# A change to a kernel

A Trainium2 kernel in Tile. Each change is traced through the code before it is run; then its result is given, and at the end why.

## The inputs

From the reference program:

~~~python
D_MODEL = 1024
BATCH = 1
SEQ = 1024
DEPTH = 1
GRID_W = 64
CTX_LEN = 256
N_MIXERS = 2
N_MOD = 6
NORM_EPS = 1e-6
NA_HEADS = 16
NA_HEAD_DIM = D_MODEL // NA_HEADS
NA_WIN_H = 8
NA_WIN_W = 16
HY_FILTER_WIDTH = 64
HY_EMB_DIM = 33
HY_BANDS = (HY_EMB_DIM - 1) // 2
HY_SHORT_WIDTH = 3
HY_DECAY_TARGET = 1e-2
HY_SHORT_DECAY_PCT = 0.3
HY_LONG_DECAY_PCT = 1.5
D_FF = 2816
FFN_CONV_WIDTH = 3
kernel_name = 'hybrid_na_hyena_diffusion_block'
~~~

The reference program's inputs, by name, type and shape:

~~~text
x: float32 [1, 1024, 1024]
c: float32 [1, 1024]
ctx: float32 [1, 256, 1024]
c_ctx: float32 [1024]
l0_w_mod: float32 [1024, 6144]
l0_b_mod: float32 [6144]
l0_norm1: float32 [1024]
l0_norm2: float32 [1024]
l0_na_w_qkv: float32 [1024, 3072]
l0_na_q_gain: float32 [64]
l0_na_k_gain: float32 [64]
l0_na_rpb: float32 [16, 15, 31]
l0_na_w_o: float32 [1024, 1024]
l0_ffn_w_up: float32 [1024, 5632]
l0_ffn_conv_w: float32 [3, 2816]
l0_ffn_conv_b: float32 [2816]
l0_ffn_w_down: float32 [2816, 1024]
l1_w_mod: float32 [1024, 6144]
l1_b_mod: float32 [6144]
l1_norm1: float32 [1024]
l1_norm2: float32 [1024]
l1_hy_w_in: float32 [1024, 3072]
l1_hy_b_in: float32 [3072]
l1_hy_short_w: float32 [3, 3072]
l1_hy_short_b: float32 [3072]
l1_hy_f_w1: float32 [33, 64]
l1_hy_f_b1: float32 [64]
l1_hy_f_w2: float32 [64, 64]
l1_hy_f_b2: float32 [64]
l1_hy_f_w3: float32 [64, 64]
l1_hy_f_b3: float32 [64]
l1_hy_f_wout: float32 [64, 2048]
l1_hy_f_freq: float32 [64]
l1_hy_d_bias: float32 [1024]
l1_hy_w_out: float32 [1024, 1024]
l1_hy_b_out: float32 [1024]
l1_ffn_w_up: float32 [1024, 5632]
l1_ffn_conv_w: float32 [3, 2816]
l1_ffn_conv_b: float32 [2816]
l1_ffn_w_down: float32 [2816, 1024]
~~~

## The kernel

This version passes the check below. Parts that the changes do not touch are left out, as marked.

~~~python
from contextlib import ExitStack
import numpy as np
import concourse.bass as bass
import concourse.tile as tile
from concourse import mybir
from concourse.masks import make_identity
from concourse._compat import with_exitstack
F32 = mybir.dt.float32
F32R = mybir.dt.float32r
AF = mybir.ActivationFunctionType
ALU = mybir.AluOpType
AX = mybir.AxisListType
PSUM = bass.MemoryType.PSUM
DRAM = bass.MemoryType.DRAM
P = 128
D = 1024
KC = D // P
SEQ = 1024
CTX = 256
ROWS, COLS = 16, 64
NB = 8
WH, WW = 8, 16
HEADS = 16
DH = 64
NPAIR = HEADS // 2
DFF = 2816
NF = DFF // P
EPS = 1e-6
SCALE = DH ** -0.5
NT = NB + CTX // P
TORD = [NB, NB + 1] + list(range(NB))
BIG = 1e30
HALF = 512
MW = 256
AHEAD = 1
# ... lines 36 to 41 stand in the diff
    nc = tc.nc
    PE, ACT, DVE, POOL, SP = nc.tensor, nc.scalar, nc.vector, nc.gpsimd, nc.sync
    def pool(name, bufs=1, space=None, side=None):
        kw = {}
        if space is not None:
            kw["space"] = space
        if side is not None:
            kw["side"] = side
        if space is not DRAM:
            kw["reuse_waits"] = "tile"
        return tc.tile_pool(name=name, bufs=bufs, **kw)
    def f(ap):
        return ap.bitcast(F32)
    xv = x.rearrange("(r b j) d -> b r j d", r=ROWS, b=NB, j=8)
    ov = out.rearrange("(r b j) d -> b r j d", r=ROWS, b=NB, j=8)
    const = ctx.enter_context(pool("const"))
    dram = ctx.enter_context(pool("dram", space=DRAM))
    ident = const.tile([P, P], F32, name="ident")
    make_identity(nc, ident)
    ones = const.tile([P, 1], F32, name="ones")
    POOL.memset(ones, 1.0)
    mhalf = const.tile([P, 4], F32, name="mhalf")
    POOL.memset(mhalf, -0.5)
    cc_sb = const.tile([P, KC, 2], F32, name="cc_sb")
    SP.dma_start(out=cc_sb, in_=cc)
    cs = const.tile([P, KC, 2], F32, name="cs")
    ACT.activation(cs, cc_sb, AF.Exp, scale=-1.0)
    DVE.tensor_scalar(cs, cs, 1.0, None, ALU.add)
    DVE.reciprocal(cs, cs)
    DVE.tensor_tensor(cs, cs, cc_sb, ALU.mult)
    c4 = const.tile([P, KC, 2, 2], F32R, name="c4")
    DVE.tensor_copy(c4[:, :, 0, :], cs)
    DVE.tensor_tensor(c4[:, :, 1, :], cs, f(c4[:, :, 0, :]), ALU.subtract)
    s1 = const.tile([P, KC, 2], F32, name="s1")
    b1 = const.tile([P, KC, 2], F32, name="b1")
    s2 = const.tile([P, KC], F32, name="s2")
# ... lines 78 to 88 stand in the diff
        htl[t] = slot(order[2 * i + 1], f"htl{t}", shape=(P, KC, P))
    wm = w_mod.rearrange("(k p) n -> p k n", p=P)
    wpool = ExitStack()
    wsb = wpool.enter_context(pool("wsb", side="right"))
    pstack = ctx.enter_context(ExitStack())
    ps = pstack.enter_context(pool("ps", space=PSUM))
    wq = {}
    wraw = {}
    def fetch_w(p, k):
        wraw[p, k] = wsb.tile([P, 3 * P], F32, tag="w", bufs=WB, name=f"wraw{p}_{k}")
        SP.dma_start(out=wraw[p, k], in_=w_qkv[p, k])
    def prep_w(p, k, raw=None):
        if raw is None:
            raw = wraw.pop((p, k))
        wh = wsb.tile([P, 3 * P], F32R, tag="w", bufs=WB, name=f"wh{p}_{k}")
        wl = wsb.tile([P, 3 * P], F32R, tag="w", bufs=WB, name=f"wl{p}_{k}")
        ACT.activation(wh, raw, AF.Copy)
        POOL.tensor_tensor(wl, raw, f(wh), ALU.subtract)
        wq[p, k] = (wh, wl)
    def norm_rows(t, sq, ss):
        ACT.activation(sq, t, AF.Square, accum_out=ss)
        DVE.tensor_scalar(ss, ss, 1.0 / D, EPS, ALU.mult, ALU.add)
        POOL.tensor_tensor(ss, ss, mhalf[:, 0:1], ALU.pow)
    att = ExitStack()
    sa = att.enter_context(pool("sa"))
    xin = {}
    def load_x(t):
        xt = sa.tile([P, D], F32, tag="pt", bufs=4, name=f"xt{t}")
        if t < NB:
            SP.dma_start(out=xt, in_=xv[t])
        else:
            SP.dma_start(out=xt, in_=ctxt[(t - NB) * P:(t - NB + 1) * P, :])
        xin[t] = xt
    def stats_x(t):
        ss = const.tile([P, 1], F32, tag="ss", bufs=3, name=f"ss{t}")
        norm_rows(xin[t], htl[t].rearrange("p a b -> p (a b)"), ss)
        DVE.tensor_scalar(xin[t], xin[t], ss, None, ALU.mult)
    def transpose_x(t):
        for g in range(2):
            pt = ps.tile([P, 4, P], F32, tag="tr", bufs=3, name=f"pt{t}_{g}")
            for k in range(4):
                PE.transpose(pt[:, k, :], xin[t][:, (4 * g + k) * P:(4 * g + k + 1) * P], ident)
            v = sa.tile([P, 4, P], F32, tag="p", bufs=4, name=f"hv{t}_{g}")
            j = 0 if t < NB else 1
            for k in range(4):
                kk = 4 * g + k
                sc, sh = s1[:, kk, j:j + 1], b1[:, kk, j:j + 1]
                if g == 0:
                    DVE.tensor_scalar(v[:, k, :], pt[:, k, :], sc, sh, ALU.mult, ALU.add)
                else:
                    ACT.activation(v[:, k, :], pt[:, k, :], AF.Identity, bias=sh, scale=sc)
            hh = hth[t][:, 4 * g:4 * g + 4, :]
            ACT.activation(hh, v, AF.Copy)
            (DVE if g == 0 else POOL).tensor_tensor(htl[t][:, 4 * g:4 * g + 4, :], v, f(hh), ALU.subtract)
    with pool("sm") as sm:
        segs = [1024, 1536, 0, 512]
        MB = 6
        mraw = {}
        def load_m(i):
            si, k2 = divmod(i, 4)
            mraw[i] = sm.tile([P, 2, HALF], F32, tag="mraw", bufs=MB, name=f"mraw{i}")
            SP.dma_start(out=mraw[i], in_=wm[:, 2 * k2:2 * k2 + 2, segs[si]:segs[si] + HALF])
        def load_w(i):
            raw = sm.tile([P, 2, 3 * P], F32, tag="wr0", bufs=4, name=f"wr0_{i}")
            SP.dma_start(out=raw, in_=w_qkv[0, 2 * i:2 * i + 2].rearrange("k p n -> p k n"))
            for k in range(2):
                prep_w(0, 2 * i + k, raw[:, k, :])
# ... lines 156 to 158 left out
        SP.dma_start(out=comb_sb, in_=comb)
        bcol = const.tile([P, 48], F32, name="bcol")
        SP.dma_start(out=bcol, in_=b_col)
        n1c = const.tile([P, KC], F32, name="n1c")
        SP.dma_start(out=n1c, in_=n1)
        n2c = const.tile([P, KC], F32, name="n2c")
        SP.dma_start(out=n2c, in_=n2)
        gain_sb = const.tile([P, 2], F32, name="gain_sb")
        SP.dma_start(out=gain_sb, in_=gains)
        cw = const.tile([P, NF, 3], F32, name="cw")
        SP.dma_start(out=cw, in_=conv_w)
        cb = const.tile([P, NF], F32, name="cb")
        SP.dma_start(out=cb, in_=conv_b)
        qg = const.tile([P, 1], F32, name="qg")
        DVE.tensor_scalar(qg, gain_sb[:, 0:1], -SCALE, None, ALU.mult)
# ... lines 174 to 176 left out
        pc = ps.tile([P, 2, KC, 2], F32, tag="po", bufs=1, name="pc")
        for si in range(4):
            pm = ps.tile([4, HALF], F32, tag="pq", bufs=2, name=f"pm{si}")
            for k2 in range(4):
                i = 4 * si + k2
                mh = sm.tile([P, 2, HALF], F32R, tag="mh", bufs=2, name=f"mh{i}")
                ml = sm.tile([P, 2, HALF], F32R, tag="ml", bufs=2, name=f"ml{i}")
                ACT.activation(mh, mraw[i], AF.Copy)
                DVE.tensor_tensor(ml, mraw[i], f(mh), ALU.subtract)
# ... lines 186 to 193 left out
                for k in range(2):
                    kk = 2 * k2 + k
                    lw = c4[:, kk, :, :].rearrange("p a b -> p (a b)")
                    PE.matmul(pm, lw, mh[:, k, :], start=(kk == 0), stop=False)
                    PE.matmul(pm, lw, ml[:, k, :], start=False, stop=(kk == KC - 1))
                if i in (13, 14):
                    stats_x(TORD[i - 13])
            row = sm.tile([4, HALF], F32, tag="mrow", bufs=1, name=f"mrow{si}")
            ACT.activation(row, pm, AF.Copy)
            for k in range(4):
                PE.matmul(pc[:, si // 2, 4 * (si % 2) + k, :], row[:, k * P:(k + 1) * P], comb_sb, start=True,
                          stop=True)
            if si == 1:
                DVE.tensor_tensor(s1, pc[:, 0], bcol[:, 8:16].unsqueeze(2).broadcast_to([P, KC, 2]), ALU.add)
                DVE.scalar_tensor_tensor(s1, s1, 1.0, n1c.unsqueeze(2).broadcast_to([P, KC, 2]), ALU.add, ALU.mult)
            if si == 3:
                DVE.tensor_tensor(b1, pc[:, 1], bcol[:, 0:8].unsqueeze(2).broadcast_to([P, KC, 2]), ALU.add)
        load_w(2)
        load_w(3)
    sb = att.enter_context(pool("att"))
    mi = sb.tile([P, 3 * P], F32, name="mi")
    SP.dma_start(out=mi, in_=mask_i)
    mr = sb.tile([P, ROWS], F32, name="mr")
    SP.dma_start(out=mr, in_=mask_r)
    bias = sb.tile([P, 5, 2 * P], F32, name="bias")
    POOL.memset(bias[:, 0, :], 0.0)
    pth, ptl = [], []
    def make_pt():
        for i in range(2):
            for l in (pth, ptl):
                l.append(sa.tile([P, 6, 2, P], F32R, tag="pt", bufs=4, name=f"pt{i}_{len(ptl)}"))
                POOL.memset(f(l[i][:, 0, 1, :]), 0.0)
                POOL.memset(f(l[i][:, 3, 0, :]), 0.0)
# ... lines 227 to 229 left out
    def qkv_gen(p):
        late = []
        for t in TORD:
            c0 = 0 if t < NB else P
            pq = ps.tile([P, 3 * P], F32, tag="pq", bufs=2, name=f"pq{p}_{t}")
            for k in range(KC):
                wh, wl = wq[p, k]
                PE.matmul(pq[:, c0:], hth[t][:, k, :], wh[:, c0:], start=(k == 0), stop=False)
                yield 1
                PE.matmul(pq[:, c0:], hth[t][:, k, :], wl[:, c0:], start=False, stop=False)
                yield 1
                PE.matmul(pq[:, c0:], htl[t][:, k, :], wh[:, c0:], start=False, stop=(k == KC - 1))
                if p + 1 == NPAIR and k == 0 and t in (2, 3, 4, 5):
                    wo_prep(t - 2)
# ... lines 244 to 246 left out
                if t == TORD[-1] and p + 1 < NPAIR:
                    prep_w(p + 1, k)
                    if k + WB - 16 < KC:
                        fetch_w(p + 1, k + WB - 16)
                yield 1
                if k == 3 and late:
                    for x in k_stack(p, late.pop()):
                        yield x
            n = (2 * P - c0) // DH
            sq = sb.tile([P, 4, DH], F32, tag="qsq", bufs=1, name=f"qsq{p}_{t}")
            ss = sb.tile([P, 4], F32, tag="qss", bufs=3, name=f"qss{p}_{t}")
            ACT.activation(sq[:, 4 - n:, :], pq[:, c0:2 * P].rearrange("p (h d) -> p h d", d=DH), AF.Square)
            DVE.tensor_reduce(ss[:, 4 - n:], sq[:, 4 - n:, :], axis=AX.X, op=ALU.add)
            DVE.tensor_scalar(ss[:, 4 - n:], ss[:, 4 - n:], 1.0 / DH, EPS, ALU.mult, ALU.add)
            POOL.tensor_tensor(ss[:, 4 - n:], ss[:, 4 - n:], mhalf[:, 4 - n:], ALU.pow)
            for h in range(2):
                v = sb.tile([P, 2, DH], F32R, tag="v", bufs=23, name=f"v{p}_{h}_{t}")
                pv = pq[:, 2 * P + h * DH:2 * P + (h + 1) * DH]
                ACT.activation(v[:, 0, :], pv, AF.Copy)
                DVE.tensor_tensor(v[:, 1, :], pv, f(v[:, 0, :]), ALU.subtract)
                vt[p, h, t] = v
                if t < NB:
                    q = sb.tile([P, 2, DH], F32, tag="q", bufs=14, name=f"q{p}_{h}_{t}")
                    DVE.tensor_tensor(q, pq[:, h * DH:(h + 1) * DH].unsqueeze(1).broadcast_to([P, 2, DH]),
                                      ss[:, h:h + 1].unsqueeze(2).broadcast_to([P, 2, DH]), ALU.mult)
                    qd[p, h, t] = q
            g, i = t // 2, t % 2
            if i == 0:
                kn[p, g] = sb.tile([P, 2, P], F32, tag="kn", bufs=2, name=f"kn{p}_{g}")
            DVE.tensor_tensor(kn[p, g][:, i, :].rearrange("p (h d) -> p h d", d=DH),
                              pq[:, P:2 * P].rearrange("p (h d) -> p h d", d=DH),
                              ss[:, 2:4].unsqueeze(2).broadcast_to([P, 2, DH]), ALU.mult)
            if t == TORD[0]:
                for h in range(2):
                    kst[p, h] = sb.tile([P, NT * P], F32R, tag="k", bufs=4, name=f"k{p}_{h}")
            if i == 1:
                late.append(g)
        for x in k_stack(p, late.pop()):
            yield x
    def k_stack(p, g):
        pt = ps.tile([P, 2, P], F32, tag="tr", bufs=3, name=f"kt{p}_{g}")
        for m in range(2):
            PE.transpose(pt[:, m, :], kn[p, g][:, m, :], ident)
        yield 2
        kdone.add((p, g))
        for h in range(2):
# ... lines 293 to 295 left out
            ACT.activation(ks[a:b], pt[a:b], AF.Copy, scale=kg[a:b])
            DVE.scalar_tensor_tensor(ks[o:o + DH], pt[a:b], kg[a:b], f(ks[a:b]), ALU.mult, ALU.subtract)
    def build_bias(hd):
        rt = sb.tile([P, 3, P], F32, tag="rpb", bufs=1, name=f"rpb{hd}")
        SP.dma_start(out=rt, in_=rpb_t[hd])
        m4 = mr.unsqueeze(2).broadcast_to([P, ROWS, 8])
        def part(i, j0):
            for j in range(2):
                POOL.tensor_tensor(bias[:, i, j * P:(j + 1) * P].rearrange("p (r c) -> p r c", c=8), m4,
                                   rt[:, j0 + j, :].rearrange("p (r c) -> p r c", c=8), ALU.subtract)
        part(3, 1)
        POOL.tensor_tensor(bias[:, 1:3, :].rearrange("p a b -> p (a b)")[:, :3 * P], mi,
                           rt.rearrange("p a b -> p (a b)"), ALU.subtract)
        part(4, 0)
    qst, pn, ctr = {}, {}, {}
    def stage_a(p, h, u):
        pt = ps.tile([P, 2, P], F32, tag="tr", bufs=3, name=f"qt{p}_{h}_{u}")
        for i in range(2):
            PE.transpose(pt[:, i, :], qd[p, h, 2 * u + i].rearrange("p a b -> p (a b)"), ident)
        qh = sb.tile([P, 2, P], F32R, tag="qh", bufs=2, name=f"qh{p}_{h}_{u}")
        ql = sb.tile([P, 2, P], F32R, tag="ql", bufs=2, name=f"ql{p}_{h}_{u}")
        ACT.activation(qh, pt, AF.Copy, scale=qg)
        DVE.scalar_tensor_tensor(ql, pt, qg, f(qh), ALU.mult, ALU.subtract)
        qst[p, h, u] = (qh, ql)
    def stage_b(p, h, t):
        qh, ql = qst[p, h, t // 2]
        lo, hi = max(t - 1, 0), min(t + 2, NB)
        nl = (hi - lo) * P
        s = ps.tile([P, 1024], F32, tag="s", bufs=1, name=f"s{p}_{h}_{t}")
        k = kst[p, h]
        for i, qq in enumerate((qh, ql)):
            PE.matmul(s[:, HALF:HALF + nl], qq[:, t % 2, :], k[:, lo * P:hi * P], start=(i == 0), stop=(i == 1))
            PE.matmul(s[:, HALF - CTX:HALF], qq[:, t % 2, :], k[:, SEQ:SEQ + CTX], start=(i == 0), stop=(i == 1))
        n = CTX + nl
        w = sa.tile([P, 640], F32, tag="p", bufs=4, name=f"p{p}_{h}_{t}")
        m = sb.tile([P, 3], F32, tag="m", bufs=4, name=f"m{p}_{h}_{t}")
        src, dst = s[:, CTX:CTX + n], w[:, :n]
        if t == 0 or t == NB - 1:
            e = 3 if t == 0 else 4
            bb = bias[:, 0:e + 1:e, :]
            src, dst = (a.rearrange("p (a b) -> p a b", b=CTX) for a in (src, dst))
        else:
            bb = bias.rearrange("p a b -> p (a b)")[:, :n]
        DVE.tensor_tensor_reduce(out=dst, in0=src, in1=bb, scale=1.0, scalar=3e38, op0=ALU.add, op1=ALU.min,
                                 accum_out=m[:, 0:1])
        ACT.activation(w[:, :n], w[:, :n], AF.Exp, bias=m[:, 0:1], scale=-1.0, accum_out=m[:, 1:2])
        DVE.reciprocal(m[:, 2:3], m[:, 1:2])
        POOL.tensor_tensor(w[:, :n], w[:, :n], m[:, 2:3].broadcast_to([P, n]), ALU.mult)
        pn[p, h, t] = w
    def stage_c(p, h, t):
        u, i = t // 2, t % 2
        lo, hi = max(t - 1, 0), min(t + 2, NB)
        nb = hi - lo
        b0 = lo - (2 * u - 1)
        w = pn.pop((p, h, t))
        th, tl = pth[u % 2], ptl[u % 2]
        pl = ps.tile([P, 3, P], F32, tag="tr", bufs=3, name=f"pl{p}_{h}_{t}")
        for j in range(nb):
            PE.transpose(pl[:, j, :], w[:, CTX + j * P:CTX + (j + 1) * P], ident)
        if i == 0:
            ctr[0] = ps.tile([P, 2, 2, P], F32, tag="tr", bufs=3, name=f"pc{p}_{h}_{u}")
        pc = ctr[0]
        for j in range(2):
            PE.transpose(pc[:, j, i, :], w[:, j * P:(j + 1) * P], ident)
        dh, dl = th[:, b0:b0 + nb, i, :], tl[:, b0:b0 + nb, i, :]
        ACT.activation(dh, pl[:, :nb, :], AF.Copy)
        DVE.tensor_tensor(dl, pl[:, :nb, :], f(dh), ALU.subtract)
        if i == 1:
            ACT.activation(th[:, 4:6], pc, AF.Copy)
            DVE.tensor_tensor(tl[:, 4:6], pc, f(th[:, 4:6]), ALU.subtract)
    def stage_d(p, h, u):
        th, tl = pth[u % 2], ptl[u % 2]
        po = ps.tile([P, 2 * P], F32, tag="po", bufs=1, name=f"po{p}_{h}_{u}")
        blks = [(j, 2 * u - 1 + j) for j in range(4) if 0 <= 2 * u - 1 + j < NB] + [(4, NB), (5, NB + 1)]
        for m, (j, kb) in enumerate(blks):
            v = vt[p, h, kb].rearrange("p a b -> p (a b)")
            PE.matmul(po, v, th[:, j].rearrange("p a b -> p (a b)"), start=(m == 0), stop=False)
            PE.matmul(po, v, tl[:, j].rearrange("p a b -> p (a b)"), start=False, stop=(m == len(blks) - 1))
        a, b = h * DH, (h + 1) * DH
        o = DH - a
        tmp = sb.tile([P, 2 * P], F32, tag="ot", bufs=1, name=f"ot{p}_{h}_{u}")
        res = sb.tile([P, 2 * P], F32, tag="or", bufs=2, name=f"or{p}_{h}_{u}")
        ACT.activation(tmp[a:b], po[o:o + DH], AF.Copy)
        DVE.tensor_tensor(res[a:b], po[a:b], tmp[a:b], ALU.add)
        SP.dma_start(out=o_dram[p, a:b, u * 2 * P:(u + 1) * 2 * P], in_=res[a:b])
    def mod_gen():
        order = [2, 3, 4, 5]
        for sgi in order:
            for hf in range(D // MW):
                s0 = sgi * D + hf * MW
                acc = sb.tile([P, MW], F32, tag="macc", bufs=1, name=f"macc{s0}")
                for k in range(KC):
                    raw = sb.tile([P, MW], F32, tag="mraw", bufs=2, name=f"mr{s0}_{k}")
                    SP.dma_start(out=raw, in_=wm[:, k, s0:s0 + MW])
                    if k == 0:
                        DVE.tensor_scalar(acc, raw, cs[:, k, 0:1], None, ALU.mult)
                    else:
                        DVE.scalar_tensor_tensor(acc, raw, cs[:, k, 0:1], acc, ALU.mult, ALU.add)
                    yield
                nk = MW // P
                if sgi in (2, 5):
                    pm = ps.tile([P, MW], F32, tag="tr", bufs=3, name=f"pmr{s0}")
                    br = sb.tile([1, MW], F32, tag="or", bufs=2, name=f"br{s0}")
                    SP.dma_start(out=br, in_=b_row[:, s0:s0 + MW])
                    PE.matmul(pm[0:1, :], ones, acc, start=True, stop=True)
                    DVE.tensor_tensor(br, pm[0:1, :], br, ALU.add)
                    gi = 0 if sgi == 2 else 1
                    SP.dma_start(out=g_dram[gi:gi + 1, hf * MW:(hf + 1) * MW], in_=br)
                else:
                    pm = ps.tile([P, nk], F32, tag="tr", bufs=3, name=f"pmc{s0}")
                    for k in range(nk):
                        PE.matmul(pm[:, k:k + 1], acc[:, k * P:(k + 1) * P], ones, start=True, stop=True)
                    dst = (b2 if sgi == 3 else s2)[:, nk * hf:nk * (hf + 1)]
                    DVE.tensor_tensor(dst, pm, bcol[:, sgi * 8 + nk * hf:sgi * 8 + nk * (hf + 1)], ALU.add)
                    if sgi == 4:
# ... lines 411 to 417 stand in the diff
            g1b.append(slot("gb", "g1b", F32))
            SP.dma_start(out=g1b[0], in_=g_dram[0:1, :].broadcast_to([P, D]))
        raw = slot("t4", f"wor{p}", F32)
        SP.dma_start(out=raw, in_=w_o[p * P:(p + 1) * P, :])
# ... lines 422 to 429 stand in the diff
        wo.append((wh, wl))
    def wo_part(t, half):
        raw = slot("r4", f"oraw{half}_{t}", F32, (P, HP, P))
        SP.dma_start(out=raw, in_=o_dram[half * HP:(half + 1) * HP, :, t * P:(t + 1) * P].rearrange("a p n -> p a n"))
        ohl = slot("t4", f"ohl{half}_{t}", shape=(P, 2, HP, P))
        oh, ol = ohl[:, 0], ohl[:, 1]
        ACT.activation(oh, raw, AF.Copy)
        DVE.tensor_tensor(ol, raw, f(oh), ALU.subtract)
        for hf in range(2):
            c = slice(hf * HALF, (hf + 1) * HALF)
            py = ps.tile([P, HALF], F32, tag="pq", bufs=2, name=f"py{half}_{t}_{hf}")
            for i in range(HP):
                wh, wl = wo[half * HP + i]
                PE.matmul(py, oh[:, i, :], wh[:, c], start=(i == 0), stop=False)
                PE.matmul(py, oh[:, i, :], wl[:, c], start=False, stop=False)
                PE.matmul(py, ol[:, i, :], wh[:, c], start=False, stop=(i == HP - 1))
# ... lines 446 to 458 stand in the diff
    fill = qkv_gen(0)
    load_x(TORD[3])
    stats_x(TORD[2])
    for i, t in enumerate(TORD):
        transpose_x(t)
        if i + 4 < NT:
            load_x(TORD[i + 4])
        if i + 3 < NT:
            stats_x(TORD[i + 3])
        if i >= AHEAD:
            while (0, 1, TORD[i - AHEAD]) not in vt:
                next(fill)
    make_pt()
    def filler(n):
        while n > 0:
            c = next(fill, None)
            if c is None:
                return
            n -= c
    def need(p, h, t):
        while (p, h, min(t + 1, NB - 1)) not in vt or (p, min(t + 1, NB - 1) // 2) not in kdone:
            filler(1)
    build_bias(0)
    need(0, 0, 1)
    stage_a(0, 0, 0)
    ns = len(steps)
    for si in range(ns + 4):
        if si < ns:
            p, h, t = steps[si]
            need(p, h, t)
            if h == 0 and t == 5:
                filler(10 ** 6)
                fill = qkv_gen(p + 1) if p + 1 < NPAIR else wo_first()
            stage_b(p, h, t)
            if t == NB - 1 and 2 * p + h + 1 < HEADS:
                build_bias(2 * p + h + 1)
        if si + 1 < ns and steps[si + 1][2] % 2 == 0:
            p, h, t = steps[si + 1]
            need(p, h, t)
            stage_a(p, h, t // 2)
        filler(6)
        if 0 <= si - 2 < ns:
            stage_c(*steps[si - 2])
        filler(5)
        if 0 <= si - 3 < ns and steps[si - 3][2] % 2 == 1:
            p, h, t = steps[si - 3]
            stage_d(p, h, t // 2)
        filler(5)
        next(mg, None)
        if si % 4:
            next(mg, None)
    for _ in mg:
        pass
    filler(10 ** 6)
# ... lines 513 to 540 stand in the diff
                kk = 4 * g + k
                if g == 0:
                    DVE.tensor_scalar(v[:, kk, :], pt[:, k, :], s2[:, kk:kk + 1], b2[:, kk:kk + 1], ALU.mult, ALU.add)
# ... lines 544 to 587 stand in the diff
            DVE.scalar_tensor_tensor(o, i, w, o, ALU.mult, ALU.add)
        tap(y8[:, :, 1:], g8[:, :, :7], w0)
        tap(y8[:, R:, 0:1], g8[:, :-R, 7:8], w0)
        tap(y8[:, 1:R, 0:1], g8[:, (NB - 1) * R:NB * R - 1, 7:8], w0)
        tap(y8[:, :, :7], g8[:, :, 1:], w2)
# ... lines 593 to 633 stand in the diff
    g = {k: np.asarray(v) for k, v in inputs.items()}
    ca = np.ascontiguousarray
    def col(v):
        return ca(v.reshape(-1, P).T)
    r, j = np.meshgrid(np.arange(ROWS), np.arange(8), indexing="ij")
    r, j = r.reshape(-1), j.reshape(-1)
    dr = r[None, :] - r[:, None]
    dc = np.stack([8 * b + j[None, :] - j[:, None] for b in (-1, 0, 1)], 1)
    r0 = np.clip(r - WH // 2, 0, ROWS - WH)
    okr = (np.arange(ROWS)[None, :] >= r0[:, None]) & (np.arange(ROWS)[None, :] < r0[:, None] + WH)
    okc = (dc >= -(WW // 2)) & (dc < WW // 2)
    ok = okr[:, r][:, None, :] & okc
    mask_i = np.where(ok, 0.0, BIG).astype(np.float32).reshape(P, 3 * P)
    mask_r = np.where(okr, 0.0, BIG).astype(np.float32)
    ir = np.clip(dr + WH - 1, 0, 2 * WH - 2)[:, None, :]
    ic = np.clip(dc + WW - 1, 0, 2 * WW - 2)
    rpb_t = ca(g["l0_na_rpb"][:, ir, ic])
    wq = g["l0_na_w_qkv"].reshape(KC, P, 3, NPAIR, P).transpose(3, 0, 1, 2, 4).reshape(NPAIR, KC, P, 3 * P)
    wu = g["l0_ffn_w_up"].reshape(KC, P, 2, NF, P).transpose(2, 3, 1, 0, 4)
    cc = np.stack([g["c"].reshape(-1), g["c_ctx"].reshape(-1)], -1).reshape(KC, P, 2).transpose(1, 0, 2)
    gains = np.stack([np.tile(g["l0_na_q_gain"], 2), np.tile(g["l0_na_k_gain"], 2)], -1)
    arrays = dict(
        x=g["x"].reshape(SEQ, D), ctxt=g["ctx"].reshape(CTX, D), cc=cc, w_mod=g["l0_w_mod"],
        b_col=col(g["l0_b_mod"]), b_row=g["l0_b_mod"].reshape(1, -1), n1=col(g["l0_norm1"]), n2=col(g["l0_norm2"]),
        w_qkv=wq, gains=gains, rpb_t=rpb_t, mask_i=mask_i, mask_r=mask_r, w_o=g["l0_na_w_o"], w_up=wu,
        conv_w=g["l0_ffn_conv_w"].reshape(3, NF, P).transpose(2, 1, 0), conv_b=col(g["l0_ffn_conv_b"]),
        w_down=g["l0_ffn_w_down"], comb=np.array([[1, 0], [0, 1], [1, 0], [0, 1]], np.float32))
    nc = _bacc.Bacc("TRN2", target_bir_lowering=False, num_devices=1)
    feeds, args = {}, {}
    for name, a in arrays.items():
        feeds[f"in_{name}_dram"] = ca(a)
        args[name] = nc.dram_tensor(f"in_{name}_dram", a.shape, mybir.dt.from_np(a.dtype), kind="ExternalInput").ap()
    args["out"] = nc.dram_tensor("out_0_dram", (SEQ, D), F32, kind="ExternalOutput").ap()
    with tile.TileContext(nc, schedule_with_timeline_sim=True) as tc:
        block_kernel(tc, **args)
    r = _run(nc, [feeds], core_ids=[0])
    return r.results[0]["out_0_dram"].reshape(1, SEQ, D)
~~~

## The check

Each version is built for the chip and then run in the instruction-level simulator with its race detector on. The run must end, and the outputs must be finite and agree with the reference within bounds. A version can fail by a data race, a semaphore race, a deadlock, NaN or inf, wrong values, a read of memory that it has not written, or a refusal by the build. The simulator fills memory that was never written with NaN and refuses most reads of bytes that still belong to an earlier tile. Tile gives a tile its slot at its first write; tiles of one tag take their slots in the order in which the code first writes them, while other ready work may be reordered; a deadlock over slots is found when the kernel is built.

## Change 1, to the kernel above

~~~diff
--- before.py
+++ after.py
@@ -36,6 +36,13 @@
 WB = 20
 FT = -2
 WS = 512
+TP = [0, 4, 1, 5, 2, 6, 3, 7]
+GROUPS = [2, 3, 3, 3]
+LA, LB = 3, 2
+DA, DB = (2, 1, 7), (2, 1, 7)
+UA = 6
+WORD = (1, 2, 6, 5, 7, 3, 4)
+DORD = (2, 1, 5, 6, 3, 7, 4)
 @with_exitstack
 def block_kernel(ctx, tc, x, ctxt, cc, w_mod, b_col, b_row, n1, n2, w_qkv, gains, rpb_t, mask_i, mask_r, w_o,
                  w_up, conv_w, conv_b, w_down, comb, out):
@@ -78,11 +85,13 @@
     b2 = const.tile([P, KC], F32, name="b2")
     o_dram = dram.tile([NPAIR, P, SEQ], F32, name="o_dram")
     g_dram = dram.tile([2, D], F32, name="g_dram")
+    x1_dram = dram.tile([NB, P, D], F32, name="x1_dram")
+    act_dram = dram.tile([NF // 2, P, 7, HALF], F32, name="act_dram")
     big = ctx.enter_context(pool("big", side="right"))
-    SLOTS = dict(gb=1, t4=2, wa=8, r4=1, rh=4, rl=4)
+    SLOTS = dict(gb=1, t4=2, wa=6, wx=2, r4=1, rh=4, rl=4)
     def slot(tag, name, dt=F32R, shape=(P, D)):
         return big.tile(list(shape), dt, tag=tag, bufs=SLOTS[tag], name=name)
-    order = ["gb", "t4", "t4"] + ["wa"] * 8 + ["r4"] + ["rh"] * 4 + ["rl"] * 4
+    order = ["gb", "t4", "t4"] + ["wa"] * 6 + ["wx"] * 2 + ["r4"] + ["rh"] * 4 + ["rl"] * 4
     hth, htl = {}, {}
     for i, t in enumerate(TORD):
         hth[t] = slot(order[2 * i], f"hth{t}", shape=(P, KC, P))
@@ -411,7 +420,7 @@
                         DVE.scalar_tensor_tensor(dst, dst, 1.0, n2c[:, nk * hf:nk * (hf + 1)], ALU.add, ALU.mult)
                 yield
     xpool = ctx.enter_context(ExitStack())
-    x1, wo, g1b = [], [], []
+    x1, wo, g1b, xsb = {}, [], [], []
     HP = NPAIR // 2
     def wo_prep(p):
         if not g1b:
@@ -422,8 +431,8 @@
         lo, hi = slice(0, WS), slice(WS, D)
         DVE.tensor_tensor(raw[:, lo], raw[:, lo], g1b[0][:, lo], ALU.mult)
         POOL.tensor_tensor(raw[:, hi], raw[:, hi], g1b[0][:, hi], ALU.mult)
-        wh = slot("wa" if p < HP else "rh", f"woh{p}")
-        wl = slot("wa" if p < HP else "rl", f"wol{p}")
+        wh = slot(("wa" if p < HP - 1 else "wx") if p < HP else "rh", f"woh{p}")
+        wl = slot(("wa" if p < HP - 1 else "wx") if p < HP else "rl", f"wol{p}")
         ACT.activation(wh, raw, AF.Copy)
         DVE.tensor_tensor(wl[:, lo], raw[:, lo], f(wh[:, lo]), ALU.subtract)
         POOL.tensor_tensor(wl[:, hi], raw[:, hi], f(wh[:, hi]), ALU.subtract)
@@ -446,13 +455,13 @@
             DVE.tensor_tensor(x1[t][:, c], py, x1[t][:, c], ALU.add)
     def wo_first():
         wpool.close()
-        xsb = xpool.enter_context(pool("xsb", side="right"))
-        x1.extend(xsb.tile([P, D], F32, name=f"x1_{t}") for t in range(NB))
-        for t in range(NB):
+        xsb.append(xpool.enter_context(pool("xsb", side="right")))
+        x1.update((t, xsb[0].tile([P, D], F32, tag="x1", bufs=NB, name=f"x1_{t}")) for t in TP)
+        for i, t in enumerate(TP):
             SP.dma_start(out=x1[t], in_=xv[t])
             wo_part(t, 0)
-            if t < HP:
-                wo_prep(HP + t)
+            if i < HP:
+                wo_prep(HP + i)
             yield 20
     steps = [(p, h, t) for p in range(NPAIR) for h in range(2) for t in range(NB)]
     mg = mod_gen()
@@ -513,28 +522,26 @@
     att.close()
     ff = ctx.enter_context(ExitStack())
     usb = ff.enter_context(pool("ffn"))
-    h2h = [usb.tile([P, KC, HALF], F32R, name=f"h2h{i}") for i in range(2)]
-    h2l = [usb.tile([P, KC, HALF], F32R, name=f"h2l{i}") for i in range(2)]
-    def prep_up(fc, part):
-        wh = slot("wa", f"uh{fc}_{part}", shape=(P, KC, P))
-        wl = slot("wa", f"ul{fc}_{part}", shape=(P, KC, P))
-        raw = slot("wa", f"uraw{fc}_{part}", F32, (P, KC, P))
-        SP.dma_start(out=raw, in_=w_up[part, fc])
-        for i in range(2):
-            c = slice(4 * i, 4 * i + 4)
-            ACT.activation(wh[:, c], raw[:, c], AF.Copy)
-            POOL.tensor_tensor(wl[:, c], raw[:, c], f(wh[:, c]), ALU.subtract)
-        return wh, wl
+    BT = {}
+    btags = ["bA"] * 12 + ["bB"] * 10 + ["wa"] * 6
+    for i, op in enumerate(WORD):
+        for j in range(4):
+            tag = btags[4 * i + j]
+            hl, kk = ("h", "l")[j // 2], j % 2
+            if tag == "wa":
+                BT[op, hl, kk] = slot(tag, f"b{op}{hl}{kk}", shape=(P, 2, HALF))
+            else:
+                BT[op, hl, kk] = usb.tile([P, 2, HALF], F32R, tag=tag, bufs=12 if tag == "bA" else 10,
+                                          name=f"b{op}{hl}{kk}")
     def h2_tile(t):
-        xn = slot("wa", f"xn{t}", F32)
+        SP.dma_start(out=x1_dram[t], in_=x1[t])
+        xn = slot("wx", f"xn{t}", F32)
         ss = const.tile([P, 1], F32, tag="ss", bufs=3, name=f"ss2{t}")
-        i, m = t // 4, t % 4
         norm_rows(x1[t], xn, ss)
         DVE.tensor_scalar(xn, x1[t], ss, None, ALU.mult)
-        v = xn.rearrange("p (k n) -> p k n", n=P)
+        v = x1[t].rearrange("p (k n) -> p k n", n=P)
         for g in range(2):
             pt = ps.tile([P, 4, P], F32, tag="tr", bufs=3, name=f"pt2{t}_{g}")
-            c = slice(4 * g, 4 * g + 4)
             for k in range(4):
                 PE.transpose(pt[:, k, :], xn[:, (4 * g + k) * P:(4 * g + k + 1) * P], ident)
             for k in range(4):
@@ -544,44 +551,105 @@
                 else:
                     ACT.activation(v[:, kk, :], pt[:, k, :], AF.Identity, bias=b2[:, kk:kk + 1],
                                    scale=s2[:, kk:kk + 1])
-            hh = h2h[i][:, c, m * P:(m + 1) * P]
-            ACT.activation(hh, v[:, c], AF.Copy)
-            DVE.tensor_tensor(h2l[i][:, c, m * P:(m + 1) * P], v[:, c], f(hh), ALU.subtract)
-    wup = {}
-    for t in range(NB):
+        return v
+    def split_b(op, m, src):
+        c = slice(m * P, (m + 1) * P)
+        for kk in range(2):
+            h, l = BT[op, "h", kk][:, :, c], BT[op, "l", kk][:, :, c]
+            r = src[:, 2 * kk:2 * kk + 2, :]
+            ACT.activation(h, r, AF.Copy)
+            DVE.tensor_tensor(l, r, f(h), ALU.subtract)
+    vv = {}
+    for t in TP:
         wo_part(t, 1)
-        h2_tile(t)
-        if t == 4:
-            wup[0, 1] = prep_up(0, 1)
-    wup[0, 0] = prep_up(0, 0)
-    g2b = slot("gb", "g2b", F32)
-    SP.dma_start(out=g2b, in_=g_dram[1:2, :].broadcast_to([P, D]))
-    acts, wds = {}, {}
-    def prep_down(fc):
-        wh = usb.tile([P, D], F32R, tag="dh", bufs=3, name=f"dh{fc}")
-        wl = usb.tile([P, D], F32R, tag="dl", bufs=3, name=f"dl{fc}")
-        for i in range(2):
-            raw = usb.tile([P, HALF], F32, tag="draw", bufs=2, name=f"draw{fc}_{i}")
-            c = slice(i * HALF, (i + 1) * HALF)
-            SP.dma_start(out=raw, in_=w_down[fc * P:(fc + 1) * P, c])
-            POOL.tensor_tensor(raw, raw, g2b[:, c], ALU.mult)
-            ACT.activation(wh[:, c], raw, AF.Copy)
-            POOL.tensor_tensor(wl[:, c], raw, f(wh[:, c]), ALU.subtract)
-        wds[fc] = (wh, wl)
-    def up_part(w, pu, split=False):
-        wh, wl = w
-        for i in ([0, 1] if split else [None]):
-            for k in range(KC):
-                for n, (ww, hh) in enumerate(((wh, h2h), (wh, h2l), (wl, h2h))):
-                    for j in ((0, 1) if i is None else (i,)):
-                        PE.matmul(pu[j], ww[:, k, :], hh[j][:, k, :], start=(k == 0 and n == 0),
-                                  stop=(k == KC - 1 and n == 2))
-    def up(fc):
-        pg = ps.tile([P, SEQ], F32, tag="s", bufs=1, name=f"pg{fc}")
-        up_part(wup.pop((fc, 1)), [pg[:, :HALF], pg[:, HALF:]], fc == 0)
-        y = slot("t4", f"y{fc}", F32)
-        ACT.activation(y, pg, AF.Identity, bias=cb[:, fc:fc + 1], scale=cw[:, fc, 1:2])
-        y8, g8 = (a.rearrange("p (m j) -> p m j", j=8) for a in (y, pg))
+        vv[t] = h2_tile(t)
+        if t < 4:
+            split_b(1, t, vv[t][:, :4])
+            split_b(2, t, vv[t][:, 4:])
+        else:
+            m = t - 4
+            b11, b21, b12, b22 = vv[m][:, :4], vv[m][:, 4:], vv[t][:, :4], vv[t][:, 4:]
+            split_b(3, m, b22)
+            POOL.tensor_tensor(b22, b22, b12, ALU.subtract)
+            DVE.tensor_tensor(b12, b12, b11, ALU.subtract)
+            POOL.tensor_tensor(b11, b22, b11, ALU.add)
+            DVE.tensor_tensor(b21, b21, b11, ALU.subtract)
+            split_b(7, m, b22)
+            split_b(5, m, b12)
+            split_b(6, m, b11)
+            split_b(4, m, b21)
+    NP2 = NF // 2
+    lo_, hi_ = slice(0, HALF), slice(HALF, SEQ)
+    uraw, uop = {}, {}
+    parts = [(i, part) for i in range(NP2) for part in (1, 0)]
+    useq = [(0, 1, 1), (0, 1, 2), (0, 0, 1), (0, 0, 2)] + [(0, part, op) for part in (1, 0) for op in WORD[2:]]
+    useq += [(i, part, op) for i, part in parts[2:] for op in WORD]
+    cnt = [0]
+    def xslot(name, dt=F32, shape=(P, 2, HALF)):
+        return xsb[0].tile(list(shape), dt, tag="x1", bufs=NB, name=name)
+    def raw_up(i, part):
+        r = [xslot(f"ur{i}_{part}_{m}") for m in range(3)]
+        for m in range(2):
+            SP.dma_start(out=r[m], in_=w_up[part, 2 * i + m].rearrange("p (a k) n -> p a (k n)", a=2))
+        a11, a12, a21, a22, t1, t2 = (r[m // 2][:, m % 2] for m in range(6))
+        DVE.tensor_tensor(t1, a21, a22, ALU.add)
+        DVE.tensor_tensor(a21, a11, a21, ALU.subtract)
+        DVE.tensor_tensor(t2, t1, a11, ALU.subtract)
+        uraw[i, part] = {1: a11, 2: a12, 6: t2, 5: t1, 7: a21, 3: a12, 4: a22}
+    def prep_up(i, part, op):
+        if (i, part) == (0, 1) and op in (1, 2):
+            s = xslot(f"u{i}_{part}_{op}", F32R)
+        else:
+            s = slot(("rh", "rl")[cnt[0] % 2], f"u{i}_{part}_{op}", shape=(P, 2, HALF))
+            cnt[0] += 1
+        r = uraw[i, part]
+        if op == 3:
+            DVE.tensor_tensor(r[3], r[2], r[6], ALU.subtract)
+        ACT.activation(s[:, 0], r[op], AF.Copy)
+        POOL.tensor_tensor(s[:, 1], r[op], f(s[:, 0]), ALU.subtract)
+        uop[i, part, op] = s
+        if op == 4 and parts.index((i, part)) + 2 < len(parts):
+            raw_up(*parts[parts.index((i, part)) + 2])
+    def up_mm(s, op, bank, start):
+        w = s.rearrange("p a (k n) -> p a k n", n=P)
+        for k in range(4):
+            bh, bl = (BT[op, hl, k // 2][:, k % 2, :] for hl in ("h", "l"))
+            for n, (a, b) in enumerate(((w[:, 0, k], bh), (w[:, 0, k], bl), (w[:, 1, k], bh))):
+                PE.matmul(bank, a, b, start=(start and k == 0 and n == 0), stop=(k == 3 and n == 2),
+                          skip_group_check=True)
+    def up_part(i, part, p1, res):
+        if part:
+            x, y, z = (ps.tile([P, HALF], F32, tag="tr", bufs=3, name=f"pg{i}_{j}") for j in range(3))
+        else:
+            x, y, z = (ps.tile([P, HALF], F32, tag=tg, bufs=n, name=f"pa{i}_{j}")
+                       for j, (tg, n) in enumerate((("pq", 2), ("pq", 2), ("po", 1))))
+        tmp = slot("r4", f"tmp{i}_{part}", F32, (P, 2, HALF))
+        u2, p5 = tmp[:, 0], tmp[:, 1]
+        def put(row, c, bank, other):
+            o = res[row][:, c]
+            if part and other is None:
+                ACT.activation(o, bank, AF.Copy)
+            elif part:
+                DVE.tensor_tensor(o, bank, other, ALU.add)
+            elif other is None:
+                DVE.tensor_tensor(o, bank, o, ALU.mult)
+            else:
+                DVE.tensor_tensor(other, bank, other, ALU.add)
+                if i == 0 and c is lo_ and row == 0:
+                    late.append((o, other))
+                else:
+                    DVE.tensor_tensor(o, other, o, ALU.mult)
+        for op in WORD:
+            bank = {2: z, 5: y, 3: y}.get(op, x)
+            up_mm(uop.pop((i, part, op)), op, bank, op in (1, 2, 5))
+            if op in (1, 6, 5):
+                ACT.activation({1: p1, 6: u2, 5: p5}[op], bank, AF.Copy)
+            else:
+                put(*{2: (0, lo_, z, p1), 7: (1, hi_, x, p5), 3: (0, hi_, y, u2), 4: (1, lo_, x, None)}[op])
+            yield
+    def conv(fc, g, y):
+        ACT.activation(y, g, AF.Identity, bias=cb[:, fc:fc + 1], scale=cw[:, fc, 1:2])
+        y8, g8 = (a.rearrange("p (m j) -> p m j", j=8) for a in (y, g))
         w0, w2 = cw[:, fc, 0:1], cw[:, fc, 2:3]
         R = ROWS
         def tap(o, i, w):
@@ -593,41 +661,133 @@
         tap(y8[:, :-R, 7:8], g8[:, R:, 0:1], w2)
         tap(y8[:, (NB - 1) * R:NB * R - 1, 7:8], g8[:, 1:R, 0:1], w2)
         ACT.activation(y, y, AF.Gelu)
-        if fc + 1 < NF:
-            wup[fc + 1, 1] = prep_up(fc + 1, 1)
-        pa = [ps.tile([P, HALF], F32, tag="tr", bufs=3, name=f"pa{fc}_{i}") for i in range(2)]
-        up_part(wup.pop((fc, 0)), pa)
-        for i in range(2):
-            c = slice(i * HALF, (i + 1) * HALF)
-            DVE.tensor_tensor(y[:, c], pa[i], y[:, c], ALU.mult)
-        ah = slot("rh", f"ah{fc}")
-        al = slot("rl", f"al{fc}")
-        ACT.activation(ah, y, AF.Copy)
-        DVE.tensor_tensor(al, y, f(ah), ALU.subtract)
-        acts[fc] = (ah, al)
-        if fc + 1 < NF:
-            wup[fc + 1, 0] = prep_up(fc + 1, 0)
-        prep_down(fc)
-    def down(f0):
-        last = f0 + 2 >= NF
-        for t in range(NB):
-            for hf in range(2):
-                c = slice(hf * HALF, (hf + 1) * HALF)
-                pd = ps.tile([P, HALF], F32, tag="pq", bufs=2, name=f"pd{f0}_{t}_{hf}")
-                for i in range(2):
-                    ah, al = (a[:, t * P:(t + 1) * P] for a in acts[f0 + i])
-                    wh, wl = (a[:, c] for a in wds[f0 + i])
-                    PE.matmul(pd, ah, wh, start=(i == 0), stop=False)
-                    PE.matmul(pd, ah, wl, start=False, stop=False)
-                    PE.matmul(pd, al, wh, start=False, stop=(i == 1))
-                DVE.tensor_tensor(x1[t][:, c], pd, x1[t][:, c], ALU.add)
-            if last:
-                SP.dma_start(out=ov[t], in_=x1[t])
-    for fc in range(NF):
-        up(fc)
-        if fc >= 2 and fc % 2 == 0:
-            down(fc - 2)
-    down(NF - 2)
+    AI = {1: 0, 2: 1, 4: 2, 5: 3, 6: 4, 7: 5, 3: 6}
+    def finish(i, y):
+        SP.dma_start(out=act_dram[i, :, 0, :], in_=y[0][:, lo_])
+        SP.dma_start(out=act_dram[i, :, 1:3, :], in_=y[1].rearrange("p (a b) -> p a b", b=HALF))
+        sa_ = slot("wx", f"sa{i}", F32, (P, 2, HALF))
+        sb_ = slot("wx", f"sb{i}", F32, (P, 2, HALF))
+        DVE.tensor_tensor(sa_[:, 0], y[0][:, hi_], y[1][:, hi_], ALU.add)
+        DVE.tensor_tensor(sa_[:, 1], sa_[:, 0], y[0][:, lo_], ALU.subtract)
+        DVE.tensor_tensor(sb_[:, 0], y[0][:, lo_], y[0][:, hi_], ALU.subtract)
+        DVE.tensor_tensor(sb_[:, 1], y[1][:, lo_], sa_[:, 1], ALU.subtract)
+        SP.dma_start(out=act_dram[i, :, 3:5, :], in_=sa_)
+        SP.dma_start(out=act_dram[i, :, 5:7, :], in_=sb_)
+    raw_up(0, 1)
+    prep_up(0, 1, 1)
+    prep_up(0, 1, 2)
+    raw_up(0, 0)
+    nprep, gens, g, y, late = 2, {}, {}, {}, []
+    for k, (i, part, op) in enumerate(useq):
+        while nprep < min(k + 1 + UA, len(useq)):
+            prep_up(*useq[nprep])
+            nprep += 1
+        if (i, part) not in gens:
+            if part:
+                p1 = slot("gb", f"p1_{i}", F32, (P, 2, HALF))
+                g[i] = [slot("wx", f"g{i}_{m}", F32) for m in range(2)]
+                y[i] = [slot("t4", f"y{i}_{m}", F32) for m in range(2)]
+            gens[i, part] = up_part(i, part, p1[:, 1 - part], g[i] if part else y[i])
+        next(gens[i, part])
+        if op == WORD[-1]:
+            if part:
+                for m in range(2):
+                    conv(2 * i + m, g[i][m], y[i][m])
+                for o, p in late:
+                    DVE.tensor_tensor(o, p, o, ALU.mult)
+                late.clear()
+            else:
+                finish(i, y[i])
+    g2b = slot("gb", "g2b", F32)
+    SP.dma_start(out=g2b, in_=g_dram[1:2, :].broadcast_to([P, D]))
+    xt = ps.tile([P, 2, HALF], F32, tag="s", bufs=1, name="dx")
+    tr = [ps.tile([P, HALF], F32, tag="tr", bufs=3, name=f"dtr{j}") for j in range(3)]
+    pq = [ps.tile([P, HALF], F32, tag="pq", bufs=2, name=f"dpq{j}") for j in range(2)]
+    po = ps.tile([P, HALF], F32, tag="po", bufs=1, name="dpo")
+    X = [xt[:, 0], xt[:, 1], tr[0], tr[1]]
+    Y = [pq[0], pq[1], po, tr[2]]
+    acc = []
+    groups, c0 = [], 0
+    for n in GROUPS:
+        groups.append(list(range(c0, c0 + n)))
+        c0 += n
+    seq = [(n, op) for n in range(len(groups)) for op in DORD]
+    raws, opa, opb = {}, {}, {}
+    rt = [0]
+    def load_raw(c):
+        for m in range(2):
+            if rt[0] % 14 < 8:
+                r = xsb[0].tile([P, D], F32, tag="x1", bufs=NB, name=f"dr{c}_{m}")
+            else:
+                r = slot("wa", f"dr{c}_{m}", F32)
+            rt[0] += 1
+            fc = 2 * c + m
+            SP.dma_start(out=r, in_=w_down[fc * P:(fc + 1) * P, :])
+            POOL.tensor_tensor(r, r, g2b, ALU.mult)
+            raws[c, m] = r
+    def prep_a(q):
+        n, op = seq[q]
+        for c in groups[n]:
+            s = usb.tile([P, 2, HALF], F32R, tag="bA", bufs=12, name=f"da{c}_{op}")
+            SP.dma_start(out=f(s[:, 1]), in_=act_dram[c, :, AI[op], :])
+            ACT.activation(s[:, 0], f(s[:, 1]), AF.Copy)
+            (DVE if op in DA else POOL).tensor_tensor(s[:, 1], f(s[:, 1]), f(s[:, 0]), ALU.subtract)
+            opa[op, c] = s
+    def prep_b(q):
+        n, op = seq[q]
+        if op == 2:
+            for g_ in ([0, 1] if n == 0 else [n + 1]):
+                if g_ < len(groups):
+                    for c in groups[g_]:
+                        load_raw(c)
+        for c in groups[n]:
+            s = usb.tile([P, 2, HALF], F32R, tag="bB", bufs=10, name=f"db{c}_{op}")
+            r0, r1 = raws[c, 0], raws[c, 1]
+            b11, b12, b21, b22 = r0[:, lo_], r0[:, hi_], r1[:, lo_], r1[:, hi_]
+            if op == 5:
+                DVE.tensor_tensor(b12, b12, b11, ALU.subtract)
+            if op == 6:
+                DVE.tensor_tensor(b12, b22, b12, ALU.subtract)
+            if op == 7:
+                DVE.tensor_tensor(b22, b12, b11, ALU.subtract)
+            if op == 4:
+                DVE.tensor_tensor(b21, b21, b12, ALU.subtract)
+            src = {2: b21, 1: b11, 5: b12, 6: b12, 3: b22, 7: b22, 4: b21}[op]
+            ACT.activation(s[:, 0], src, AF.Copy)
+            (DVE if op in DB else POOL).tensor_tensor(s[:, 1], src, f(s[:, 0]), ALU.subtract)
+            opb[op, c] = s
+    def down_mm(q):
+        n, op = seq[q]
+        start, cs_, bank = op in (2, 1, 5), groups[n], (Y if op in (2, 5, 3) else X)
+        row, col = {2: (0, 0), 1: (0, 0), 5: (1, 1), 6: (0, 1), 3: (0, 1), 7: (1, 1), 4: (1, 0)}[op]
+        last = n == len(groups) - 1
+        for j in range(4):
+            o = bank[j]
+            for ci, c in enumerate(cs_):
+                a, b = opa[op, c], opb[op, c]
+                ah, al = (a[:, i, j * P:(j + 1) * P] for i in range(2))
+                PE.matmul(o, ah, b[:, 0], start=(start and ci == 0), stop=False, skip_group_check=True)
+                PE.matmul(o, ah, b[:, 1], start=False, stop=False, skip_group_check=True)
+                PE.matmul(o, al, b[:, 0], start=False, stop=(ci == len(cs_) - 1), skip_group_check=True)
+            t = j + 4 * row
+            d = acc[t][:, col * HALF:(col + 1) * HALF]
+            DVE.tensor_tensor(d, o, d, ALU.add)
+            if last and op in (1, 3, 7, 4):
+                SP.dma_start(out=ov[t, :, :, col * HALF:(col + 1) * HALF], in_=d)
+    for q in range(LB):
+        prep_b(q)
+    for q in range(LA):
+        prep_a(q)
+    for t in range(NB):
+        a_ = slot(("rh", "rl")[t % 2], f"acc{t}", F32)
+        SP.dma_start(out=a_, in_=x1_dram[t])
+        acc.append(a_)
+    for q in range(len(seq)):
+        if q + LB < len(seq):
+            prep_b(q + LB)
+        if q + LA < len(seq):
+            prep_a(q + LA)
+        down_mm(q)
 def kernel(**inputs):
     import concourse.bacc as _bacc
     from concourse.bass_utils import run_bass_kernel_spmd as _run
~~~

### Trace

1. The diff in order.
 - New constants. `x1_dram` and `act_dram` are DRAM tiles. `wa` is split into `wa` 6 and `wx` 2.
 - `wo_prep` puts p=3 in `wx`. `x1` becomes a dict in tag `x1`, bufs 8, walked in order `TP`.
 - `h2h`/`h2l` become 28 `BT` tiles in `bA` 12, `bB` 10 and `wa` 6. `h2_tile` saves x1 to DRAM, then overwrites x1. `split_b` forms seven operands.
 - `up_part` becomes a seven-product scheme on `tr`, `pq` and `po` banks. `finish` writes `act_dram`.
 - The down phase uses seven products per pair of chunks, all 8 banks, and `acc` in `rh`/`rl`.

2. Space. `big` is 1+2+6+2+1+4+4 = 20 slots of 4 KiB, the same as before. `order` also has 20 entries. `usb` is 22 × 4 = 88 KiB; the old pool was 64 + 12 + 12 + 4 = 92 KiB. `xsb` stays at 32 KiB. PSUM is `tr` 3, `pq` 2, `po` 1 and `s` 2 = 8 banks. Nothing grows.

3. Does `wo_prep(3)` find `wx` free? Entries 9 and 10 of `order` are `htl[2]` and `hth[3]`. It runs at t=5 of the last pair, after their last matmuls at t=2 and t=3. `wo_prep(2)` at t=4 takes entries 7 and 8, `htl[1]` and `hth[2]`, also finished.

4. Is x1 overwritten before it is saved? `SP.dma_start(out=x1_dram[t], in_=x1[t])` is traced before any write of `v = x1[t]...`, so Tile makes the writers wait for that DMA. The transposes read `xn`, a different tile. `acc` reads `x1_dram[t]` back as a tracked DRAM tile.

5. The B side in the up phase. `TP` is 0,4,1,5,..., so at t=4, m=0, `vv[0]` exists. After `split_b(3, b22)`: b22 = B22−B12 = T3, b12 = B12−B11 = T1, b11 = T3+B11 = T2, b21 = B21−T2. Ops 1 and 2 were split from b11 and b21 at t=0, before these overwrites. Each op gets columns m=0..3, so every `BT` tile is fully written. With 4 tiles per op, `bA` holds ops 1, 2 and 6; `bB` holds 5, 7 and half of 3; `wa` holds the other half of 3 and op 4: 12, 10 and 6.

6. The A side. t1 = A21+A22, a21 = A11−A21, t2 = t1−A11, and at op 3 a12 = A12−t2. Op 2's read of a12 comes earlier in both `useq` orders. These are Winograd's S1, S3, S2 and S4.

7. Up banks. x: op 1 starts, giving P1, copied to p1. z: op 2 gives P2, and row 0 lo = P1+P2. x after op 6 is P1+P6, copied to u2. y: op 5 starts, copied to p5. x after op 7 is U3, and row 1 hi = U3+P5. y after op 3 is P5+P3, plus u2, giving row 0 hi. x after op 4 is U3+A22(B21−T2), giving row 1 lo. All four are the right blocks. Accumulation after a read relies on the written bits. The Trainium skill's PSUM page says only TensorE changes them and permits a synchronised mid-group read. Each bank holds one tile, so no other start clears them.

8. Could the i=0 interleave multiply by an unwritten y? Part 0 op 2 runs at k=3, before `conv`. It only does `DVE.tensor_tensor(other, bank, other, ALU.add)` and appends to `late`; the multiply runs after `conv` has written y. `p1[:, 1]` is part 0's half, so part 1 does not disturb it. `tmp0_1` and `tmp0_0` share `r4` with one slot, but a slot is given at first write, which is op 6. Part 0's op 6 comes after all of part 1.

9. Slots `rh`/`rl`. Before product k, items through k+6 are prepared, so at most seven are live. Item j reuses the slot of j−8, that is k−2, already multiplied. For `x1`: `raw_up(0,1)` takes 3, ops 1 and 2 take 2, and `raw_up(0,0)` takes 3, total 8. `raw_up(1,1)` is traced after the last read of `ur0_1`. No cycle appears.

10. `wx` and `t4`. `g{i}` takes both `wx`; `sa`/`sb` first write after both convs. `g{i+1}` first writes at op 2 of the next i, after `finish(i)`. `y` uses both `t4`, and conv of i+1 follows `finish(i)`. `gb` passes from `p1_i` to the next, and then to `g2b`.

11. `act_dram` indices. 0 = A11, and 1:3 = y[1] lo, hi = A12, A22. 3 = S1, 4 = S1−A11 = S2, 5 = A11−A21 = S3, 6 = A12−S2 = S4. `AI` maps 1, 2, 4, 5, 6, 7, 3 to exactly these. Reads in `prep_a` follow writes to the same DRAM tile, which Tile orders.

12. Down B. Op 5: b12 = T1. Op 6: b12 = B22−T1 = T2. Op 3 takes B22. Op 7: b22 = T2−B11 = T3. Op 4: b21 = B21−T2. Order `DORD` reads B22 before op 7 overwrites it and b21 at op 2 before op 4.

13. Down output. (0,0) gets P2 and P1. (1,1) gets P5 then U3. (0,1) gets U2 then P5+P3. (1,0) gets U3+P4. X restarts at op 1 and Y at ops 2 and 5, only with `ci == 0`. In the last group, stores at ops 1, 3, 7 and 4 are each block's final addition. X and Y use eight different banks.

14. Down slots. `bA`: ops q..q+3 with 3 chunks = 12 of 12. `bB`: q..q+2 = 9 of 10. Raws: group 0 is rt 0–3; group 1 is 4–9; group 2 is 10–15, whose 14 and 15 reuse group 0's `x1` slots, last read in `prep_b(6)`. Group 3 is 16–21: with 14 and 15 live that makes 8 in `x1`, since group 1's were last read in `prep_b(13)`. The `wa` raws wait only for up products already traced.

15. Legality. Pool instructions touch SBUF only. Each DVE addition has at most one PSUM input. Is `f(s[:, 1])` by DMA unrounded at the matmul? It is rewritten by the subtraction with an F32R output first. The final `ov[t, :, :, half]` is (16, 8, 512) against [128, 512], the same row-to-partition correspondence as the earlier (16, 8, 1024) store. `skip_group_check=True` is passed where groups reopen; the builder's handling is not visible.

16. Weighing. No certain fault appears. The algebra closes in both phases and the tight pools (`x1` 8, `bA` 12, `rh`/`rl` 8) each just suffice. The riskiest access is part 0's early op 2 at i=0, closed by `late.append((o, other))`. Rounding in the seven-product scheme grows mildly, but the high/low splits keep it small. The forecast is a pass, with some risk left in the build's checks.

Verdict before the run: it passes the check (chance of passing: 84 in 100).

### Result

The version passed the check.

## Why change 1 passed

A near version read memory that it had not written, or went out of bounds:

~~~text
RuntimeError: Attempt to read data for sbuf tensor y0_0_10417 (id: 1640) accessed memory that's potentially conflicting with
  - ohl1_3_10231 (line 93, id: 1617)
~~~

From that version to this one:

~~~diff
--- before.py
+++ after.py
@@ -625,5 +625,5 @@
                        for j, (tg, n) in enumerate((("pq", 2), ("pq", 2), ("po", 1))))
         tmp = slot("r4", f"tmp{i}_{part}", F32, (P, 2, HALF))
-        u2, u3 = tmp[:, 0], tmp[:, 1]
+        u2, p5 = tmp[:, 0], tmp[:, 1]
         def put(row, c, bank, other):
             o = res[row][:, c]
@@ -636,12 +636,15 @@
             else:
                 DVE.tensor_tensor(other, bank, other, ALU.add)
-                DVE.tensor_tensor(o, other, o, ALU.mult)
+                if i == 0 and c is lo_ and row == 0:
+                    late.append((o, other))
+                else:
+                    DVE.tensor_tensor(o, other, o, ALU.mult)
         for op in WORD:
             bank = {2: z, 5: y, 3: y}.get(op, x)
             up_mm(uop.pop((i, part, op)), op, bank, op in (1, 2, 5))
-            if op in (1, 6, 7):
-                ACT.activation({1: p1, 6: u2, 7: u3}[op], bank, AF.Copy)
+            if op in (1, 6, 5):
+                ACT.activation({1: p1, 6: u2, 5: p5}[op], bank, AF.Copy)
             else:
-                put(*{2: (0, lo_, z, p1), 5: (1, hi_, y, u3), 3: (0, hi_, y, u2), 4: (1, lo_, x, None)}[op])
+                put(*{2: (0, lo_, z, p1), 7: (1, hi_, x, p5), 3: (0, hi_, y, u2), 4: (1, lo_, x, None)}[op])
             yield
     def conv(fc, g, y):
@@ -675,5 +678,5 @@
     prep_up(0, 1, 2)
     raw_up(0, 0)
-    nprep, gens, g, y = 2, {}, {}, {}
+    nprep, gens, g, y, late = 2, {}, {}, {}, []
     for k, (i, part, op) in enumerate(useq):
         while nprep < min(k + 1 + UA, len(useq)):
@@ -691,4 +694,7 @@
                 for m in range(2):
                     conv(2 * i + m, g[i][m], y[i][m])
+                for o, p in late:
+                    DVE.tensor_tensor(o, p, o, ALU.mult)
+                late.clear()
             else:
                 finish(i, y[i])
~~~

The easiest break is at the first pair, where `useq` runs part 0's ops 1 and 2 at k=2 and 3, before part 1 has finished. For part 0, `put` multiplies the product into `res[0][:, lo_]`, a half of `y0_0`. That tile is first written only in `conv`, called at k=8 when part 1 reaches op 4. The line that holds it is `late.append((o, other))`, under `i == 0 and c is lo_ and row == 0`. The sum stays in `p1`'s second half, and the loop over `late` multiplies after both `conv` calls and before `finish`.

The near version multiplied at once. Its message names `y0_0` against `ohl1_3`, a `t4` tile from `wo_part(3, 1)`, the last but one in `TP`. This is that early read: the new tile had no data and the bytes still carried the old owner's. The rule comes from the stated check and the message.

The same edit closes a second gap. With the unchanged `WORD`, op 5 comes before op 7, yet the near version's op 5 added `u3`, which only op 7 wrote. Now op 5 is copied to `p5`, and op 7 adds it to the bank. That fault alone was not run.

On a chip. No chip run of this version is shown, and a pass in the simulator leaves that open.

The trace in hindsight. The forecast was right. Step 8 decided it: it asked whether part 0's op 2 at k=3 could multiply by an unwritten `y`, and closed it with the `late` list. Step 7 gives the right data flow for `p5`, though it does not ask about op order. The pass settles step 15's doubt about `skip_group_check=True` for this build, and shows that the rounding which step 16 called mild stayed within the check's bounds. Step 16's rounding remark was an estimate; no step needed a left-out line.

To carry over. When a change interleaves two passes over shared result tiles, list for each early step the first write of every tile it reads, and compare it with that step's place in the loop, including parking buffers such as `p5`.
